# A change to a kernel

A Trainium2 kernel in raw Bass. Each change is traced through the code before it is run; then its result is given, and at the end why.

## The inputs

From the reference program:

~~~python
D_MODEL = 2048
BATCH = 1
SEQ = 512
DEPTH = 1
DEC_BATCH = 1
DEC_SEQ = 64
PAST_LEN = 512
CHUNK = 64
LEFT_CHUNKS = 8
ATT_WINDOW = LEFT_CHUNKS * CHUNK
BAND = ATT_WINDOW + CHUNK
D_ATT = D_MODEL // 2
D_SSM = D_MODEL - D_ATT
HEAD_DIM = 64
N_ATT_HEADS = D_ATT // HEAD_DIM
REL_CLIP = 2 * CHUNK
SSM_GROUP = 16
N_SSM_GROUPS = D_SSM // SSM_GROUP
SSM_STATE = 64
PEER_HEADS = 8
PEER_TOPK = 16
N_KEYS = 128
N_EXPERTS = N_KEYS * N_KEYS
PEER_DKEY = 256
PEER_DHALF = PEER_DKEY // 2
PEER_BLOCK = 128
DN_ALPHA = (2.0 * DEPTH) ** 0.25
DN_BETA = (8.0 * DEPTH) ** -0.25
LN_EPS = 1e-5
RMS_EPS = 1e-6
kernel_name = 'hybrid_stream_encoder_chunkattn_s5_peer_step'
~~~

The reference program's inputs, by name, type and shape:

~~~text
x_prompt: float32 [1, 512, 2048]
x_sample: float32 [1, 64, 2048]
cache_attn_k: float32 [1, 1, 512, 16, 64]
cache_attn_v: float32 [1, 1, 512, 16, 64]
state_ssm_re: float32 [1, 1, 64, 64]
state_ssm_im: float32 [1, 1, 64, 64]
w_in: float32 [1, 2048, 4096]
rel_bias: float32 [1, 16, 257]
norm_attn_g: float32 [1, 1024]
ssm_a_re: float32 [1, 64, 64]
ssm_a_im: float32 [1, 64, 64]
ssm_log_dt: float32 [1, 64]
ssm_b_re: float32 [1, 64, 64, 16]
ssm_b_im: float32 [1, 64, 64, 16]
ssm_c_re: float32 [1, 64, 16, 64]
ssm_c_im: float32 [1, 64, 16, 64]
ssm_d: float32 [1, 64, 16]
ssm_glu_w: float32 [1, 64, 16, 16]
ssm_glu_b: float32 [1, 64, 16]
norm_ssm_g: float32 [1, 1024]
w_out: float32 [1, 2048, 2048]
ln1_g: float32 [1, 2048]
ln1_b: float32 [1, 2048]
peer_wq: float32 [1, 2048, 2048]
peer_keys: float32 [1, 8, 2, 128, 128]
peer_u: float32 [1, 16384, 2048]
peer_v: float32 [1, 16384, 2048]
ln2_g: float32 [1, 2048]
ln2_b: float32 [1, 2048]
~~~

## The kernel

This version passes the check below. Parts that the changes do not touch are left out, as marked.

~~~python
import math
from contextlib import ExitStack
import numpy as np
import concourse.bass as bass
from concourse import mybir
F32 = mybir.dt.float32
U32 = mybir.dt.uint32
ALU = mybir.AluOpType
ACT = mybir.ActivationFunctionType
AX = mybir.AxisListType
P = 128
D = 2048
KT = D // P
TP, TS = 512, 64
T = TP + TS
CH = 64
H, DH = 16, 64
# ... lines 18 to 20 left out
BW = TP + P
GRP, SG, SN = 64, 16, 64
SL = 8
GP = GRP // 2
NW = SL + 1
PH, TOPK, NKEY = 8, 16, 128
KK = PH * TOPK
NA = TS + P
NB = T - NA
CA, CB = NA // SL, NB // SL
CSMP = TS // SL
TILES = [(TS, P), (0, TS), (NA, P), (NA + P, P), (NA + 2 * P, P)]
STEPS = [KK, KK // 2, KK, KK, KK]
NT = len(TILES)
# ... lines 35 to 41 left out
NE = 2 * KK
# ... lines 43 to 49 left out
C2 = float(np.float32(2 * math.pi - C1))
C3 = float(np.float32(2 * math.pi - C1 - C2))
PI_IN = 3.1415925
W_U, W_Q, W_K, W_V, W_MIX, W_WQ = 0, 8, 16, 24, 32, 48
N_UA, N_QA, N_KA, N_VA = 0, 8, 16, 24
# ... lines 55 to 59 left out
def slab_weight(n):
    for first, w, count in ((N_UA, W_U, 8), (N_QA, W_Q, 24), (N_MA, W_MIX, 16), (N_WA, W_WQ, 16), (N_VB, W_V, 8),
# ... lines 62 to 65 left out
ROWS = ([("u", 0, s) for s in range(STEPS[0])] + [("u", 1, s) for s in range(STEPS[1])]
        + [("v", 0, s) for s in range(STEPS[0])] + [("v", 1, s) for s in range(STEPS[1])]
        + [("u", 2, s) for s in range(KK)] + [("v", 2, s) for s in range(KK)]
        + [("v", 3, s) for s in range(KK)] + [("v", 4, s) for s in range(KK)])
R_V0 = STEPS[0] + STEPS[1]
R_V1 = R_V0 + STEPS[0]
R_U2 = R_V1 + STEPS[1]
R_V2 = R_U2 + KK
# ... lines 74 to 80 stand in the diff
    out = []
    for i in range(NR):
        free = [j for j in range(len(SLOT_FROM)) if i >= SLOT_FROM[j]]
        j = min(free, key=lambda j: (-1 if held[j] is None else held[j], j))
        turns[j] += 1
# ... lines 86 to 91 left out
UNITS = UNITS_A + UNITS_B
NUA, NUB = len(UNITS_A), len(UNITS_B)
PER = {0: 4, 1: 6}
class Chain:
# ... lines 96 to 101 left out
    def zero(self):
        if self.n:
            self.eng.sem_clear(self.sem)
        self.n = 0
def build(nc, a, o):
    ctx = ExitStack()
    with ctx:
        sem = lambda name: ctx.enter_context(nc.semaphore(name))
        arena = ctx.enter_context(nc.sbuf_tensor("arena", [P, 53120], F32))
        low = ctx.enter_context(nc.psum_tensor("low", [P, 2048], F32))
        acc = ctx.enter_context(nc.psum_tensor("acc", [P, 2048], F32))
        L = [low[:, 512 * j:512 * j + 512] for j in range(4)]
        def at(off, n, parts=P):
            return arena[0:parts, off:off + n]
        CONST, GWO, FO, WO, KO, VO, VSO, XO = 0, 768, 1792, 6656, 10752, 15360, 18432, 19456
        H1, H2, H3, H4, H5, H6, H7, H8 = 25600, 28672, 31744, 34880, 35904, 38080, 42176, 44224
        ident, ones, blk = (at(CONST + 128 * i, P) for i in range(3))
        iota = at(384, TOPK)
# ... lines 120 to 129 left out
        kT = at(KO, 8 * T).rearrange("p (m t) -> p m t", m=8)
        vA = at(VO, 8 * NA).rearrange("p (m t) -> p m t", m=8)
        vB = at(VO, 8 * NB).rearrange("p (m t) -> p m t", m=8)
        qA = at(46848, 8 * NA).rearrange("p (m t) -> p m t", m=8)
        qB = at(H3, 8 * NB).rearrange("p (m t) -> p m t", m=8)
        uPA = at(H7, 8 * NA).rearrange("p (m s c) -> p m s c", m=8, s=SL)
        uPB = at(H1, 8 * NB).rearrange("p (m s c) -> p m s c", m=8, s=SL)
        U8A = at(43712, GRP * CA).rearrange("p (g c) -> p g c", g=GRP)
# ... lines 138 to 152 stand in the diff
        tab = [at(H5 + 512 * j, 512) for j in range(4)]
        Tt = [t[:, 0:256].rearrange("p (g n) -> p g n", g=2) for t in tab]
        CAy = [t[:, 256:512].rearrange("p (r n) -> p r n", r=2) for t in tab]
        GTb = [t[:, 0:256] for t in tab]
# ... lines 157 to 167 left out
        StA = [at(H6 + 576 * j, 576) for j in range(2)]
        PTA = [at(H6 + 1152 + 320 * j, 320) for j in range(2)]
# ... lines 170 to 186 left out
        mixA = at(H4, KT * NA).rearrange("p (m t) -> p m t", m=KT)
# ... lines 188 to 191 left out
        x1s = [at(H8, D), at(H7, D), xhatB, xhatB, xhatB]
        lane = lambda ab, k: ab[k // 8][:, k % 8, :]
        catA, catB = (qA, tokA), (qB, tokB)
        half = lambda ab, c: ab[c // 2][:, 4 * (c % 2):4 * (c % 2) + 4, :]
        scored = [at(48384, D), at(H6, D), at(H6, D), at(KO + 6144, D), at(XO, D)]
        onehot = [at(50432, D)] + [at(H6 + D, D)] * 4
        idx = at(FO, 640).bitcast(U32)
        dots, wts = (at(FO + 640 + 640 * i, 640) for i in range(2))
        idxe = at(FO + 1920, NE).bitcast(U32)
        sh2 = at(FO + 2176, 256)
        hv = at(FO + 2432, 32)
        hi = at(FO + 2464, 32).bitcast(U32)
        i12 = at(FO + 2496, 256).rearrange("p (c h k) -> p c h k", c=2, h=PH)
        topv = at(FO + 2752, 128).rearrange("p (h k) -> p h k", h=PH)
        topp = at(FO + 2880, 128).bitcast(U32)
        pos2 = at(FO + 3008, 256)
        row = [at(FO + 3264 + 128 * i, 128) for i in range(2)]
        hs8 = at(FO + 3520, 8)
        bns = at(FO + 3528, 24).rearrange("p (a b) -> p a b", a=4)
        bna = at(FO + 3552, 2)
        lnr = at(FO + 3554, 2)
        cand, cand2 = (at(FO + 3556 + 256 * i, 256) for i in range(2))
        gl = at(FO + 4068, 128)
        rowg = [at(FO + 4196 + 128 * i, 128) for i in range(5)]
        assert 4196 + 640 <= 4864
        slot = [at(H8 + D * j, D) for j in range(4)] + [at(H7, D), at(H4, D)]
        ud = [at(WO + D * j, D).rearrange("p (k e) -> p k e", k=KT) for j in range(4)]
        astg = [at(H2 + D + NSD * j, NSD) for j in range(2)]
        vstage = at(H4, D)
        x1f = [at(KO + 6144, D), at(H6, D), at(KO + 4096, D), at(WO, D), at(WO + D, D)]
        vsum = [at(XO, D), at(H6 + D, D), at(H2, D)]
        lng2, lnb2 = lngB, lnbB
        uscrA = nc.dram_tensor("u_scratch_a", [1024, SL, CA], F32).ap()
        uscrB = nc.dram_tensor("u_scratch_b", [1024, SL, CB], F32).ap()
        yscrA = nc.dram_tensor("y_scratch_a", [1024, SL, CA], F32).ap()
        yscrB = nc.dram_tensor("y_scratch_b", [1024, SL, CB], F32).ap()
        kext = nc.dram_tensor("kernel_scratch", [GRP, SG, 15 * SG], F32).ap()
# ... lines 229 to 233 left out
        x1scr = nc.dram_tensor("x1_scratch", [NT, P, D], F32).ap()
# ... lines 235 to 268 left out
        keys_in, score_done, score_out = sem("keys_in"), sem("score_done"), sem("score_out")
        gx, ge, idx_ready = sem("gate_logits"), sem("gate_exp"), sem("idx_ready")
        placed = sem("x1_placed")
        got = [sem(f"row_got{j}") for j in range(len(SLOT_FROM))]
# ... lines 273 to 282 left out
        dve_chain, act_chain, pool_chain = sem("dve_chain"), sem("act_chain"), sem("pool_chain")
        block = ctx.enter_context(nc.Block())
        @block.sync
        def _(sp):
            def weights(first, count):
                for n in range(first, first + count):
                    if n >= 2:
                        sp.wait_ge(slab_done, n - 1)
                    sp.dma_start(wring[n % 2].rearrange("p k c -> p (k c)"), a["w"][slab_weight(n)]
                                 ).then_inc(w_in[n % 2], 16)
            def ca_store(g):
                sp.wait_ge(ca_built, g + 1)
                sp.dma_start(cscr[g], CAz[g % 4][:, :, SG:NW * SG]).then_inc(ca_stored[g % 4], 16)
# ... lines 296 to 314 left out
            def tokens(t, xin):
                t0, n = TILES[t]
                for r0 in range(0, P, n):
                    sp.dma_start(xin[r0:r0 + n], a["x_tok"][t0:t0 + n, :]).then_inc(xt_in, 16)
# ... lines 319 to 326 stand in the diff
                if g == 12:
                    sp.dma_start(xB, a["x_b"].rearrange("(k p) t -> p k t", p=P)).then_inc(xb_in, 16)
            ca_store(GP - 1)
            gt_store(GP - 1)
            weights(N_UB[0], 2)
# ... lines 332 to 342 left out
            sp.dma_start(o["v_t"].rearrange("(m p) t -> p m t", p=P)[:, :, 0:NA], vA).then_inc(kv_out, 16)
            for m in range(2, NPAIR):
                pair_in(0, m)
            weights(N_MA, 2)
# ... lines 347 to 353 left out
            weights(N_MA + 2, 16)
            sp.wait_ge(xin_free, 1)
            tokens(1, xinA)
            weights(N_WA, 16)
            weights(N_UB[4], 4)
            weights(N_VB, 4)
# ... lines 360 to 366 left out
            weights(N_VB + 4, 2)
            for g in range(GP):
                g_table(g)
            weights(N_VB + 6, 2)
# ... lines 371 to 373 left out
            weights(N_KB, 8)
            weights(N_QB, 2)
# ... lines 376 to 379 left out
            sp.wait_ge(y_stored[1], 16 * SL)
            sp.dma_start(yB, yscrB.rearrange("(m p) s c -> p m (s c)", p=P)).then_inc(y_moved[1], 16)
            weights(N_QB + 2, 6)
            sp.wait_ge(slab_out, N_QB)
            sp.dma_start(o["k_t"].rearrange("(m p) t -> p m t", p=P), kT).then_inc(kv_out, 16)
# ... lines 385 to 388 left out
            weights(N_MB, 2)
# ... lines 390 to 395 left out
            weights(N_MB + 2, 16)
# ... lines 397 to 399 left out
            weights(N_WB + 2, 14)
            sp.wait_ge(score_done, 4 * NT)
            sp.wait_ge(x1_stored, 16 * NT)
# ... lines 403 to 411 left out
            for j in range(EB):
                experts_in(j)
                if j >= 4:
                    products_out(j - 4)
                if j == 16:
                    sp.dma_start(lng2, a["ln2_g"].partition_broadcast(P)).then_inc(ln2_in, 16)
# ... lines 418 to 424 stand in the diff
            sp.dma_start(x1f[1][0:TS], x1scr[1, 0:TS, :]).then_inc(early_in, 16)
            sp.dma_start(vsum[1][0:TS], vscr[1, 0:TS, :]).then_inc(early_in, 16)
            sp.dma_start(vsum[2][0:TS], vscr[1, TS:P, :]).then_inc(early_in, 16)
            sp.wait_ge(ud_used, EB)
            for t in (3, 4):
                sp.dma_start(x1f[t], x1scr[t]).then_inc(late_in, 16)
            for k, t in enumerate((2, 0, 1, 3, 4)):
# ... lines 432 to 434 left out
            sp.wait_ge(outs, 16 * (NT + 1))
        @block.gpsimd
        def _(pool):
# ... lines 438 to 441 left out
            pool.dma_start(kext.rearrange("(g a) h n -> (a h) g n", a=8)[:, :, 0:7 * SG],
                           zer.rearrange("p (g n) -> p g n", g=8)).then_inc(zeros_stored, 16)
            pool.wait_ge(ext_stored, 16)
            shifted = bass.AP(tensor=escr.tensor, offset=P - 1, ap=[[EXT, H], [-1, P], [1, BW]])
            pool.dma_start(mscr, shifted).then_inc(mscr_made, 16)
            pool.wait_ge(zeros_stored, 16)
# ... lines 448 to 463 stand in the diff
                pairs = slice(GP // 2 * hf, GP // 2 * hf + GP // 2)
                for b in range(2):
                    pool.wait_ge(ke_stored[b], 16 * 8 * (hf + 1))
                for k in range(SL):
                    for g2 in range(2):
                        pool.dma_start(tscr.rearrange("a (k h) g n -> g k h a n", k=SL)[g2, k][:, pairs, :],
                                       kext.rearrange("(a g) h n -> g h a n", g=2)[g2, :, pairs, k * SG:k * SG + P]
                                       ).then_inc(t_made[hf], 16)
            pool.wait_ge(y_stored[0], 16 * SL)
            pool.dma_start(yA.rearrange("p (m n) -> p m n", m=8), yscrA.rearrange("(m p) s c -> p m (s c)", p=P)
                           ).then_inc(y_moved[0], 16)
# ... lines 475 to 487 stand in the diff
                else:
                    pool.wait_ge(v_stored, 32)
                pool.indirect_dma_start(
                    out=slot[j], out_offset=None, in_=a["peer_" + kind],
                    in_offset=bass.IndirectOffsetOnAxis(ap=idx[:, t * KK + s:t * KK + s + 1], axis=0)
                    ).then_inc(got[j], 16)
            def e_products(e):
# ... lines 495 to 497 left out
                pool.indirect_dma_start(
                    out=dots[:, 3 * KK + e:3 * KK + e + 1], out_offset=None, in_=ascr,
# ... lines 500 to 502 left out
                pool.dma_start(vscr[k], vstage).then_inc(v_stored, 16)
            for i in range(R_V3 - 16):
                gather(i)
                if i == R_V1 + 5:
# ... lines 507 to 513 stand in the diff
                gather(R_V3 - 16 + k)
                e_products(2 * k)
                e_products(2 * k + 1)
            for k in range(NE):
                gather(R_V3 + k)
# ... lines 519 to 521 left out
        def _(act):
            link = Chain(act, act_chain)
            for name, dst in (("a_re", are), ("a_im", aim), ("log_dt", ldt), ("h0_re", h0r), ("h0_im", h0i)):
                act.dma_start(dst, a[name]).then_inc(ssm_in, 16)
            for name, dst in (("b_re", Br), ("b_im", Bi), ("c_re", Cr), ("c_im", Ci)):
                act.dma_start(dst, a[name].rearrange("p (g h) -> p g h", g=GP)).then_inc(ssm_in, 16)
            act.dma_start(relb, a["rel_bias"]).then_inc(relb_in, 16)
            for name, dst in (("ident", ident), ("block", blk), ("iota", iota), ("ssm_d", dvec), ("glu_b", glub),
                              ("g_attn", gA), ("g_ssm", gS)):
                act.dma_start(dst, a[name]).then_inc(consts_in, 16)
# ... lines 532 to 539 left out
            def out_of(n, dst, src, scale=None):
                act.wait_ge(slab_done, n + 1)
                if scale is None:
                    nc.scalar.copy(dst, src).then_inc(slab_out, 1)
                else:
                    nc.scalar.activation(dst, src, ACT.Copy, scale=scale).then_inc(slab_out, 1)
            def u_out(n, m, dst, width):
                out_of(n, dst[:, m], L[n % 2][:, 0:width].rearrange("p (c s) -> p s c", s=SL))
            def u_round(group, uP, uscr, U8, count):
# ... lines 549 to 552 left out
                for k in range(SL):
                    act.dma_start(U8[k * SG:(k + 1) * SG],
                                  uscr.rearrange("(g h) s c -> s h g c", h=SG)[SL - 1 - k]).then_inc(u_moved[group], 16)
# ... lines 556 to 559 left out
                act.wait_ge(gtr, g + 1)
                if g >= 4:
                    act.wait_ge(s_done, g - 3)
                    act.wait_ge(gt_stored[g % 4], 16 * (g // 4))
                nc.scalar.copy(GT[g % 4], gtp[g % 2]).then_inc(gt_ready, 1)
# ... lines 565 to 574 stand in the diff
                if g >= 2:
                    act.wait_ge(ke_stored[g % 2], 16 * (g // 2))
                nc.scalar.copy(KE[g % 2].rearrange("p (g n) -> p g n", g=2),
                               acc[0:SG, 0:1024].rearrange("p (g n) -> p g n", g=2)[:, :, 0:P]
                               ).then_inc(k_out, 1)
# ... lines 580 to 584 left out
                act.dma_start(kext[2 * g:2 * g + 2].rearrange("g h n -> h g n")[:, :, 7 * SG:15 * SG],
# ... lines 586 to 598 left out
            def y_store(group, count, yscr, U8):
                act.wait_ge(y_out[group], count)
                for t in range(SL):
                    act.dma_start(yscr.rearrange("(g h) s c -> s h g c", h=SG)[t],
                                  U8[t * SG:(t + 1) * SG]).then_inc(y_stored[group], 16)
            y_store(0, 2, yscrA, U8A)
            def exp(u):
                b = u < NUA
                rows, keys = shape(u)
                S, stat = (StB, StA)[b][u % 2], (st, stA)[b][u % 2]
                act.wait_ge(mn_ready, u + 1)
                nc.scalar.activation(S[0:rows, 0:keys], S[0:rows, 0:keys], ACT.Exp, bias=stat[0:rows, 0:1],
                                     scale=-1.0, accum_out=stat[0:rows, 1:2]).then_inc(ex_done, 1)
# ... lines 612 to 614 left out
            def p_out(u):
                rows, keys = shape(u)
# ... lines 617 to 620 left out
                if rows == TS:
# ... lines 622 to 625 left out
            def o_copy(group, m):
                act.wait_ge(o_done, (0, NUA)[group] + PER[group] * (m + 1))
                if group == 0:
                    nc.scalar.copy(qA[:, m, :], L[(3, 0)[m % 2]][:, 0:NA]).then_inc(o_out, 1)
# ... lines 630 to 641 left out
            nc.scalar.activation(sqA, qA.rearrange("p m t -> p (m t)"), ACT.Square).then_inc(sq_ready, 1)
# ... lines 643 to 655 left out
            def slabs_out(first, count, dst, width):
                for i in range(count):
                    out_of(first + i, dst[:, i, :], L[(first + i) % 2][:, 0:width])
# ... lines 659 to 663 left out
            def ln1_out(t):
# ... lines 665 to 670 left out
                act.dma_start(x1scr[t], x1s[t]).then_inc(x1_stored, 16)
            def scores(t):
                src = acc if t < NGA else low
                if t == NT - 1:
                    act.wait_ge(x1_stored, 16 * NT)
# ... lines 676 to 678 left out
                ins.then_inc(score_out, 1)
# ... lines 680 to 682 left out
            def activated(t):
# ... lines 684 to 686 left out
                n = STEPS[t]
                nc.scalar.activation(gl[:, 0:n], dots[:, t * KK:t * KK + n], ACT.Gelu).then_inc(act_ready, 1)
            def chunk(q):
                act.wait_ge(e_got[q % 4], 16 * EC * (q // 4 + 1))
                act.wait_ge(wts_ready, max(NGU, NGU + q - 7))
                nc.scalar.activation(gl[:, EC * (q % 8):EC * (q % 8) + EC],
                                     dots[:, 3 * KK + EC * q:3 * KK + EC * q + EC], ACT.Gelu).then_inc(act_ready, 1)
# ... lines 694 to 720 left out
            for i in range(8):
                out_of(N_VB + i, vB[:, i, :], L[i % 2][:, 0:NB])
# ... lines 723 to 729 left out
            for i in range(8):
                out_of(N_KB + i, kT[:, i, NA:T], L[i % 2][:, 0:NB])
# ... lines 732 to 740 left out
            for i in range(8):
                out_of(N_QB + i, qB[:, i, :], L[i % 2][:, 0:NB], DH ** -0.5)
# ... lines 743 to 786 left out
            for i in range(8, 16):
                out_of(N_MB + i, mixB[:, i, :], L[i % 2][:, 0:NB])
            for t in range(NGA, NT):
# ... lines 790 to 792 left out
            for t in range(NGA, NT):
# ... lines 794 to 815 left out
        def _(dve):
            link = Chain(dve, dve_chain)
            tt, ts_, stt = nc.vector.tensor_tensor, nc.vector.tensor_scalar, nc.vector.scalar_tensor_tensor
# ... lines 819 to 823 left out
            link(nc.vector.tensor_copy(ext[:, 0:511], relb[:, 0:1].to_broadcast([H, 511])))
# ... lines 825 to 828 left out
            link(ts_(nr, th, 1.0 / (2 * math.pi), MAGIC, ALU.mult, ALU.add))
            link(ts_(nr, nr, -MAGIC, None, ALU.add))
            for c in (C1, C2, C3):
                link(stt(th, nr, -c, th, ALU.mult, ALU.add))
            link(ts_(rn, th, PI_IN, -PI_IN, ALU.min, ALU.max))
            link(ts_(tb, rn, -1.0, None, ALU.mult))
            link(tt(tb, tb, rn, ALU.max))
            ts_(tb, tb, -1.0, math.pi / 2, ALU.mult, ALU.add).then_inc(sq_r, 1)
            dve.wait_ge(trig, 3)
            w = lambda t, k: t[:, :, k]
            link(nc.vector.memset(w(Wr, 0), 1.0))
            link(nc.vector.memset(w(Wi, 0), 0.0))
            link(tt(w(Wr, 1), er, cosv, ALU.mult))
            link(tt(w(Wi, 1), er, sinv, ALU.mult))
            link(ts_(nr, w(Wr, 1), -1.0, None, ALU.add))
            link(tt(ta, are, are, ALU.mult))
            link(tt(tb, aim, aim, ALU.mult))
            link(tt(den, ta, tb, ALU.add))
            link(nc.vector.reciprocal(den, den))
            link(tt(ta, nr, are, ALU.mult))
            link(tt(tb, w(Wi, 1), aim, ALU.mult))
            link(tt(ta, ta, tb, ALU.add))
            link(tt(fr, ta, den, ALU.mult))
            link(tt(ta, w(Wi, 1), are, ALU.mult))
            link(tt(tb, nr, aim, ALU.mult))
            link(tt(ta, ta, tb, ALU.subtract))
            link(tt(fi, ta, den, ALU.mult))
            bch = lambda t: t.unsqueeze(2).to_broadcast([P, GP, SG])
            link(tt(tm[0], Br, bch(fr), ALU.mult))
            link(tt(tm[1], Bi, bch(fi), ALU.mult))
            link(tt(tm[2], Bi, bch(fr), ALU.mult))
# ... lines 860 to 865 stand in the diff
                link(tt(dr, ta, tb, ALU.subtract))
                link(tt(ta, ar, bi, ALU.mult))
                link(tt(tb, ai, br, ALU.mult))
                link(tt(di, ta, tb, ALU.add))
# ... lines 870 to 890 stand in the diff
            g_build(1)
            mp = lambda r, k: Mp[:, r, :, k]
            link(nc.vector.tensor_copy(mp(0, 0), w(Wr, SL)))
            link(nc.vector.tensor_copy(mp(1, 0), w(Wi, SL)))
            for k in range(7):
                times(mp(0, k + 1), mp(1, k + 1), mp(0, k), mp(1, k), mp(0, 0), mp(1, 0))
            link.zero()
            for g in range(2, GP):
                g_build(g)
            def local_steps(Hs, nb):
                full = [P, 2, GP, nb]
                sP, sQ = (scan[q][:, 0:2 * GP * nb].rearrange("p (r g b) -> p r g b", r=2, g=GP) for q in range(2))
                m8 = lambda r: Mp[:, r, :, 0].unsqueeze(1).unsqueeze(3).to_broadcast(full)
                col = lambda c: Hs[:, :, :, 1:].rearrange("p r g (b c) -> p r g b c", c=8)[:, :, :, :, c]
                for c in range(7):
# ... lines 906 to 908 left out
                    link(tt(nxt, nxt, sP, ALU.add))
                    link(tt(nxt[:, 0], nxt[:, 0], sQ[:, 1], ALU.subtract))
                    link(tt(nxt[:, 1], nxt[:, 1], sQ[:, 0], ALU.add))
                    yield
            def carried(Hs, b):
                full = [P, 2, GP, 8]
                sP, sQ = (scan[q].rearrange("p (r g k) -> p r g k", r=2, g=GP) for q in range(2))
                e = Hs[:, :, :, 8 * b:8 * b + 1].to_broadcast(full)
                dst = Hs[:, :, :, 8 * b + 1:8 * b + 9]
                link(tt(sP, e, Mp[:, 0].unsqueeze(1).to_broadcast(full), ALU.mult))
                link(tt(sQ, e, Mp[:, 1].unsqueeze(1).to_broadcast(full), ALU.mult))
                link(tt(dst, dst, sP, ALU.add))
                link(tt(dst[:, 0], dst[:, 0], sQ[:, 1], ALU.subtract))
                link(tt(dst[:, 1], dst[:, 1], sQ[:, 0], ALU.add))
# ... lines 923 to 930 left out
            dve.sem_inc(h_ready, 1)
            link.zero()
            dve.wait_ge(consts_in, 16 * 8)
            for m in range(8):
                ins = tt(GW[:, m, :].rearrange("p (g k) -> p g k", g=8),
                         glw[:, m, :].unsqueeze(1).to_broadcast([P, 8, SG]),
                         blk.rearrange("p (g k) -> p g k", g=8), ALU.mult)
            ins.then_inc(gw_ready, 1)
            def front(u):
# ... lines 940 to 950 left out
                if j < 0:
                    rows, keys, bias = TS, T, Mb[0:TS, hh, 0:T]
                else:
                    rows, keys, bias = P, P * (j + 1), Mb[:, hh, TP - P * j:BW]
                src = acc[0:rows, 1024 * (u % 2):1024 * (u % 2) + keys] if A else L[u % 2][:, 0:keys]
                nc.vector.tensor_tensor_reduce(S[0:rows, 0:keys], src, bias, -1.0, HIGHEST, ALU.add, ALU.min,
                                               accum_out=stat[0:rows, 0:1]).then_inc(mn_ready, 1)
            def back(u):
                A = u < NUA
                rows = TS if UNITS[u][2] < 0 else P
                stat, dg = (st, stA)[A][u % 2], (dgB, dgA)[A][u % 2]
                dve.wait_ge(ex_done, u + 1)
                link(nc.vector.reciprocal(stat[0:rows, 2:3], stat[0:rows, 1:2]))
                ts_(dg[0:rows, 0:rows], ident[0:rows, 0:rows], stat[0:rows, 2:3], None, ALU.mult).then_inc(p_ready, 1)
            front(0)
            for u in range(NUA):
# ... lines 967 to 969 left out
                if u == 23:
                    dve.wait_ge(y_moved[0], 16)
                    for m in range(8):
                        ym = yA[:, NA * m:NA * m + NA]
                        ins = stt(ym, uPA[:, m].rearrange("p s c -> p (s c)"), dvec[:, m:m + 1], ym, ALU.mult, ALU.add)
                    ins.then_inc(yd_ready, 1)
            link.zero()
# ... lines 977 to 980 left out
            for m in range(8):
                ins = stt(qA[:, m, :], qA[:, m, :], gA[:, m:m + 1], rsA[0], ALU.mult, ALU.mult)
# ... lines 983 to 985 left out
            for m in range(8):
                sc_ = lambda x: x.rearrange("p (s c) -> p s c", s=SL)
                ins = stt(tokA[:, m, :].rearrange("p (c s) -> p s c", s=SL), sc_(yA[:, NA * m:NA * m + NA]),
                          gS[:, m:m + 1], sc_(rsA[1]), ALU.mult, ALU.mult)
            ins.then_inc(cat_ready, 1)
            def ln1(t, xin, xhat, lng, lnb, src, between):
# ... lines 992 to 998 left out
                stt(xhat, xin, ALPHA, src[:, :], ALU.mult, ALU.add).then_inc(res_ready, 1)
                dve.wait_ge(res_ready, t + 1)
                dve.sem_inc(xin_free, 1)
# ... lines 1002 to 1009 left out
                stt(lnr[:, 1:2], bna[:, 0:1], -1.0, lnr[:, 0:1], ALU.mult, ALU.mult).then_inc(nb_ready, 1)
# ... lines 1011 to 1013 left out
                tt(x1s[t], xhat, lnb, ALU.add).then_inc(x1_ready, 1)
                dve.wait_ge(x1_ready, t + 1)
                link.zero()
# ... lines 1017 to 1022 left out
            def head(t, h):
# ... lines 1024 to 1026 left out
                link(nc.vector.tensor_copy(i12[:, :, h, :], hi.rearrange("p (c k) -> p c k", c=2)))
                cd = cand.rearrange("p (a b) -> p a b", a=TOPK)
                link(tt(cd, hv[:, 0:16].unsqueeze(2).to_broadcast([P, TOPK, TOPK]),
                        hv[:, 16:32].unsqueeze(1).to_broadcast([P, TOPK, TOPK]), ALU.add))
                top16(topv[:, h, :], topp[:, 16 * h:16 * h + 16], cand, cand2)
                link.zero()
            def decode(t, between):
                pu = pos2.bitcast(U32)
                link(nc.vector.tensor_scalar(pu[:, 0:KK], topp, 4, None, ALU.logical_shift_right))
                link(nc.vector.tensor_scalar(pu[:, KK:2 * KK], topp, 15, None, ALU.bitwise_and))
                link(nc.vector.tensor_copy(pos2, pu))
                full = [P, PH, TOPK, TOPK]
                eq = onehot[t]
                e4 = eq.rearrange("p (h k j) -> p h k j", h=PH, k=TOPK)
                for c in range(2):
                    pc = pos2[:, KK * c:KK * c + KK].rearrange("p (h k) -> p h k", h=PH)
                    link(tt(e4, pc.unsqueeze(3).to_broadcast(full),
                            iota.unsqueeze(1).unsqueeze(1).to_broadcast(full), ALU.is_equal))
                    between()
                    link(tt(e4, e4, i12[:, c].unsqueeze(2).to_broadcast(full), ALU.mult))
                    between()
                    link(nc.vector.reduce_sum(row[c], eq.rearrange("p (k j) -> p k j", j=TOPK), AX.X))
                    between()
                link(stt(idx[:, t * KK:(t + 1) * KK], row[0], float(NKEY), row[1], ALU.mult, ALU.add))
                if STEPS[t] < KK:
                    link(nc.vector.tensor_copy(idx[TS:P, t * KK:t * KK + STEPS[t]],
                                               idx[TS:P, t * KK + STEPS[t]:(t + 1) * KK]))
                if t >= NGU:
                    flat = pos2[:, 0:KK]
# ... lines 1056 to 1064 stand in the diff
                rv = rowg[t].rearrange("p (h k) -> p h k", h=PH)
                dve.wait_ge(ge, t + 1)
                link(nc.vector.reduce_sum(hs8, rv, AX.X))
                link(nc.vector.reciprocal(hs8, hs8))
                link(tt(wts[:, t * KK:(t + 1) * KK].rearrange("p (h k) -> p h k", h=PH), rv,
                        hs8.unsqueeze(2).to_broadcast([P, PH, TOPK]), ALU.mult))
                if STEPS[t] < KK:
                    link(nc.vector.tensor_copy(wts[TS:P, t * KK:t * KK + STEPS[t]],
                                               wts[TS:P, t * KK + STEPS[t]:(t + 1) * KK]))
                link.zero()
            def weighted(t):
                n = STEPS[t]
                dve.wait_ge(act_ready, t + 1)
                wv_ = wts[:, t * KK:t * KK + n]
                link(tt(wv_, wv_, gl[:, 0:n], ALU.mult))
                dve.sem_inc(wts_ready, 1)
            def weighted_chunk(q):
                dve.wait_ge(act_ready, NGU + q + 1)
                wv_ = wts[:, 3 * KK + EC * q:3 * KK + EC * q + EC]
                link(tt(wv_, wv_, gl[:, EC * (q % 8):EC * (q % 8) + EC], ALU.mult))
                dve.sem_inc(wts_ready, 1)
            def place(t, src):
                link(nc.vector.tensor_copy(acc[:, :], src))
                dve.sem_inc(placed, 1)
            def one_row(i):
                kind, t, s = ROWS[i]
                j, turn, _ = PLACE[i]
                if kind == "u" and s == 0 and t:
                    if t == 2:
                        dve.wait_ge(x1p_in, 16)
                    place(t, x1s[1] if t == 1 else x1f[2])
                if kind == "v" and s == 0 and t < NGU:
                    weighted(t)
                if t >= NGU and s % EC == 0:
                    weighted_chunk((t - NGU) * (KK // EC) + s // EC)
                if i == R_V3:
                    dve.wait_ge(a_out, EB)
                dve.wait_ge(got[j], 16 * turn)
                if kind == "u":
                    stt(slot[j], slot[j], 1.0, acc[:, :], ALU.mult, ALU.mult,
                        accum_out=dots[:, t * KK + s:t * KK + s + 1]).then_inc(used, 1)
                    if s == STEPS[t] - 1:
                        dve.wait_ge(used, i + 1)
                        dve.sem_inc(dots_ready, 1)
                    return
                wv_ = wts[:, t * KK + s:t * KK + s + 1]
                two = t >= NGU
                held = low[:, :] if two and s % 2 else acc[:, :]
                if s < (2 if two else 1):
                    ts_(held, slot[j], wv_, None, ALU.mult).then_inc(used, 1)
                else:
                    dve.wait_ge(used, i - 1 if two else i)
                    stt(held, slot[j], wv_, held, ALU.mult, ALU.add).then_inc(used, 1)
                if s < STEPS[t] - 1:
                    return
                dve.wait_ge(used, i + 1)
                if t < NGA:
# ... lines 1122 to 1124 left out
                    dve.sem_inc(staged, 1)
                elif t == 2:
                    link(stt(x1f[2], x1f[2], ALPHA, acc[:, :], ALU.mult, ALU.add))
                else:
                    if t == NGU:
                        dve.wait_ge(late_in, 32)
                    link(stt(x1f[t], x1f[t], ALPHA, acc[:, :], ALU.mult, ALU.add))
                    link(tt(x1f[t], x1f[t], low[:, :], ALU.add))
            order = iter(range(NR))
            at_row = [0]
            def rows(n=1):
                for _ in range(n):
                    at_row[0] += 1
                    one_row(next(order))
            def rows_to(i):
                rows(i - at_row[0])
            def ln2(k, t, between):
# ... lines 1142 to 1151 left out
                stt(lnr[0:n, 1:2], bna[0:n, 0:1], -1.0, lnr[0:n, 0:1], ALU.mult, ALU.mult).then_inc(nb2, 1)
                between()
                dve.wait_ge(xh2, k + 1)
                link(tt(y, y, lng2[0:n], ALU.mult))
                tt(y, y, lnb2[0:n], ALU.add).then_inc(y_ready, 1)
                dve.wait_ge(y_ready, k + 1)
                link.zero()
            nothing = lambda: None
# ... lines 1160 to 1172 stand in the diff
            decode(1, rows)
            rows(2)
            dve.wait_ge(s_out, GP + 8)
            link(nc.vector.tensor_copy(HsB[:, :, :, 0], hcar))
            for _ in local_steps(HsB, CB // 8):
                rows()
            for b in range(CB // 8):
                carried(HsB, b)
                rows()
            link(nc.vector.tensor_copy(last[:, 0], HsB[:, :, :, CB]))
            dve.sem_inc(h_ready, 1)
            link.zero()
# ... lines 1185 to 1189 left out
            for m in range(8):
                ym = yB[:, NB * m:NB * m + NB]
                ins = stt(ym, uPB[:, m].rearrange("p s c -> p (s c)"), dvec[:, m:m + 1], ym, ALU.mult, ALU.add)
                if m % 4 == 3:
                    if m == 7:
                        ins.then_inc(yd_ready, 1)
                    rows()
            rows_to(104)
            for m in range(8):
# ... lines 1199 to 1201 left out
                if m % 2:
                    rows()
            rows(2)
            dve.wait_ge(rt_done, 3)
            link(nc.vector.reciprocal(rsB, rsB))
            for m in range(8):
                ins = stt(tokB[:, m, :].rearrange("p (c s) -> p s c", s=SL), sc_(yB[:, NB * m:NB * m + NB]),
                          gS[:, m:m + 1], sc_(rsB), ALU.mult, ALU.mult)
            link(ins)
            dve.sem_inc(rs_used, 1)
            dve.sem_inc(cat_ready, 1)
            link.zero()
            front(NUA)
            for v in range(NUB):
# ... lines 1216 to 1218 left out
                rows()
                back(u)
                rows()
            rows(2)
            dve.wait_ge(rt_done, 4)
            link(nc.vector.reciprocal(rsB, rsB))
            for m in range(8):
                ins = stt(qB[:, m, :], qB[:, m, :], gA[:, m:m + 1], rsB, ALU.mult, ALU.mult)
            link(ins)
            dve.sem_inc(cat_ready, 1)
            link.zero()
            rows(64)
            for t in range(NGA, NT):
                ln1(t, xinB, xhatB, lngB, lnbB, low, rows)
                rows(2)
            rows(60)
            dve.wait_ge(keys_in, 48)
            dve.wait_ge(score_out, 3)
            left = max(0, R_U2 - at_row[0] - 8)
            for h in range(PH):
                rows(min(left // PH, 4))
                head(2, h)
            decode(2, rows)
            rows_to(R_U2 + 4)
            gate(2)
            dve.wait_ge(score_out, 5)
            for t in (3, 4):
                for h in range(PH):
                    rows(5)
                    head(t, h)
                decode(t, rows)
                rows(8)
                if t == 3:
                    gate(3)
            rows(16)
            gate(4)
            rows_to(R_V3)
            dve.wait_ge(ln2_in, 32)
            ln2(0, 2, nothing)
            dve.wait_ge(early_in, 80)
            link(stt(x1f[0], x1f[0], ALPHA, vsum[0], ALU.mult, ALU.add))
            s0 = slice(0, TS)
            link(stt(x1f[1][s0], x1f[1][s0], ALPHA, vsum[1][s0], ALU.mult, ALU.add))
            link(tt(x1f[1][s0], x1f[1][s0], vsum[2][s0], ALU.add))
            ln2(1, 0, rows)
            ln2(2, 1, rows)
            rows_to(R_V4 + 17)
            ln2(3, 3, rows)
            rows_to(NR)
            ln2(4, 4, nothing)
        @block.tensor
        def _(pe):
            mm = nc.tensor.matmul
            def slab(n, rhs, width):
                pe.wait_ge(w_in[n % 2], 16 * (n // 2 + 1))
                if n >= 2:
                    pe.wait_ge(slab_out, n - 1)
                for k in range(KT):
                    ins = mm(L[n % 2][:, 0:width], wring[n % 2][:, k, :], rhs(k), start=k == 0, stop=k == KT - 1)
                ins.then_inc(slab_done, 1)
            xa, xb = (lambda k: xA[:, k, :]), (lambda k: xB[:, k, :])
            pe.wait_ge(xa_in, 16)
            for m in range(8):
                slab(N_UA + m, xa, NA)
            pe.wait_ge(consts_in, 16 * 8)
            def g_turn(g):
# ... lines 1285 to 1287 left out
                for r in range(2):
                    ins = nc.tensor.transpose(gtp[g % 2][:, P * r:P * r + P],
                                              Gb[g % 2][:, r].rearrange("p k h -> p (k h)"), ident)
                ins.then_inc(gtr, 1)
# ... lines 1292 to 1299 stand in the diff
                if g:
                    pe.wait_ge(k_out, g)
                for g2 in range(2):
                    dst = acc[0:SG, 512 * g2:512 * g2 + P]
                    for r in range(2):
                        ins = mm(dst, Gb[g % 2][hf(g2), r, 0, :], CAz[g % 4][hf(g2), r, 0:P], start=r == 0, stop=r == 1)
                ins.then_inc(k_done, 1)
                pe.wait_ge(gt_ready, g + 1)
                pe.wait_ge(u_moved[0], 16 * SL)
# ... lines 1309 to 1319 left out
            for m in range(NPAIR):
                nc.tensor.transpose(acc[:, P * m:P * m + P], vA[:, m, TS:NA], ident)
                ins = nc.tensor.transpose(acc[0:TS, 1024 + P * m:1024 + P * m + P], vA[:, m, 0:TS], ident)
            ins.then_inc(vt_done, 1)
            pe.wait_ge(xb_in, 16)
            for q in range(2):
                slab(N_UB[q], xb, NB)
            pe.wait_ge(vt_out, 1)
            pe.wait_ge(h_ready, 1)
            def y_pair(group, g, dst, U8, Hs, width):
                pe.wait_ge(y_in[g % 4], 32 * (g // 4 + 1 + 8 * group))
                for g2 in range(2):
                    d = dst[g2]
# ... lines 1333 to 1340 left out
            def score(u):
# ... lines 1342 to 1348 left out
                if j < 0:
                    sc = acc[0:TS, 1024 * (u % 2):1024 * (u % 2) + T]
                    mm(sc[:, 0:TP], qA[hf(hh), m, 0:TS], cK[b][hf(hh)], start=True, stop=True)
                    ins = mm(sc[:, TP:T], qA[hf(hh), m, 0:TS], kT[hf(hh), m, 0:TS], start=True, stop=True)
                elif j == 0:
                    ins = mm(acc[:, 1024 * (u % 2):1024 * (u % 2) + P], qA[hf(hh), m, TS:NA], kT[hf(hh), m, TS:NA],
                             start=True, stop=True)
                else:
                    n = P * (j + 1)
                    ins = mm(L[u % 2][:, 0:n], qB[hf(hh), m, P * (j - 1):P * j], kT[hf(hh), m, TS:TS + n],
# ... lines 1359 to 1426 left out
            def residual(t, mix, base, dst):
                t0, n = TILES[t]
                for f in range(KT):
                    cols = mix[:, f, t0 - base:t0 - base + n]
                    ins = nc.tensor.transpose(dst[0:n, P * f:P * f + P], cols, ident)
                    if n < P:
                        ins = mm(dst[n:P, P * f:P * f + P], cols, ident, start=True, stop=True)
                ins.then_inc(mt_done, 1)
            def turned(t, banks):
                pe.wait_ge(x1_ready, t + 1)
                for c in range(4):
                    if 4 * t + c >= 2:
                        pe.wait_ge(x1t_out, 4 * t + c - 1)
                    for q in range(4):
                        f = 4 * c + q
                        ins = nc.tensor.transpose(banks[c % 2][:, P * q:P * q + P], x1s[t][:, P * f:P * f + P], ident)
                    ins.then_inc(x1t_done, 1)
            def scores(t, qp, base, keys, dst):
                t0, n = TILES[t]
                if t:
                    pe.wait_ge(score_out, t)
                for c in range(4):
                    for q in range(4):
                        for r0 in range(0, P, n):
                            ins = mm(dst[r0:r0 + n, 512 * c + P * q:512 * c + P * q + P],
# ... lines 1452 to 1477 left out
            pe.wait_ge(u_moved[1], 16 * SL)
# ... lines 1479 to 1553 left out
            pe.wait_ge(x1t_out, 4 * NT)
# ... lines 1555 to 1560 left out
            pe.wait_ge(score_out, NT)
# ... lines 1562 to 1572 left out
def _layouts(i):
    f = {k: np.asarray(v) for k, v in i.items()}
    tok = np.concatenate([f["x_sample"][0], f["x_prompt"][0]], axis=0)
    slab = lambda w: w.reshape(KT, P, -1, P).transpose(2, 1, 0, 3).reshape(-1, P, D)
# ... lines 1577 to 1624 left out
~~~

## The check

Each version is built for the chip and then run in the instruction-level simulator with its race detector on. The run must end, and the outputs must be finite and agree with the reference within bounds. A version can fail by a data race, a semaphore race, a deadlock, NaN or inf, wrong values, a read of memory that it has not written, or a refusal by the build. The simulator fills memory that was never written with NaN and refuses most reads of bytes that still belong to an earlier tile. The race detector takes semaphore waits and drains, with what follows from them, as order. Queue order serves between TensorE's matmuls and transposes, except in the row-tile case below; on another engine it does not order a compute instruction's write after an earlier compute instruction's read, whatever the distance. It also counts as data races, when nothing orders them, two engines on one PSUM bank and 32-partition quadrant, reads included; two matmuls from different row tiles of one tiling mode into one bank and quadrant; and two Pool instructions in which different Q7 cores both read or both write the same 16 partitions, the cores being counted from each operand's start partition. A wait on an engine's compute instruction covers its earlier compute instructions. Most reads of SBUF or PSUM bytes last written under another tensor's name are refused, padding included.

## Change 1, to the kernel above

~~~diff
--- before.py
+++ after.py
@@ -74,7 +74,7 @@
 R_V3 = R_V2 + KK
 R_V4 = R_V3 + KK
 NR = len(ROWS)
-SLOT_FROM = [0, 0, 0, 0, STEPS[0] + 6, R_U2 + 16]
+SLOT_FROM = [0, 0, TOPK, TOPK, STEPS[0] + 6, R_U2 + 16]
 def ring():
     held = [None] * len(SLOT_FROM)
     turns = [0] * len(SLOT_FROM)
@@ -138,15 +138,17 @@
         U8B = at(H2, GRP * CB).rearrange("p (g c) -> p g c", g=GRP)
         HsA = at(45248, 2 * GP * (CA + 1)).rearrange("p (r g c) -> p r g c", r=2, g=GP)
         HsB = at(H3, 2 * GP * (CB + 1)).rearrange("p (r g c) -> p r g c", r=2, g=GP)
-        Br, Bi, Cr, Ci = (at(H6 + 512 * i, 512).rearrange("p (g h) -> p g h", g=GP) for i in range(4))
-        Wr, Wi, NWi = (at(H6 + 2048 + 288 * i, 288).rearrange("p (g k) -> p g k", g=GP) for i in range(3))
-        sm = [at(H6 + 2912 + 32 * i, 32) for i in range(30)]
+        NBi, Br, Bi, Cr, Ci = (at(H6 + 512 * i, 512).rearrange("p (g h) -> p g h", g=GP) for i in range(5))
+        BrBi, NBiBr = (at(H6 + o_, 1024).rearrange("p (r g h) -> p r g h", r=2, g=GP) for o_ in (512, 0))
+        Wr, NWi, NWr, Wi = (at(H6 + 2560 + 288 * i, 288).rearrange("p (g k) -> p g k", g=GP) for i in range(4))
+        WrNWi, NWiNWr = (at(H6 + 2560 + 288 * i, 576).rearrange("p (r g k) -> p r g k", r=2, g=GP) for i in range(2))
+        sm = [at(H4 + 32 * i, 32) for i in range(30)]
         (are, aim, ldt, h0r, h0i, dt, er, th, rn, cosv, sinv, nr, den, fr, fi, ta, tb) = sm[:17]
         Mp = at(52480, 512).rearrange("p (r g k) -> p r g k", r=2, g=GP)
         Gb = [at(FO + 256 * j, 256).rearrange("p (r k h) -> p r k h", r=2, k=SL) for j in range(2)]
         CAz = [at(FO + 512 + 288 * j, 288).rearrange("p (r n) -> p r n", r=2) for j in range(4)]
-        tD = [at(FO + 1664 + 128 * j, 128).rearrange("p (k h) -> p k h", k=SL) for j in range(2)]
-        tP = [at(FO + 1920 + 144 * j, 144).rearrange("p (k h) -> p k h", k=NW) for j in range(2)]
+        tD = [at(FO + 3744 + 256 * j, 256).rearrange("p (r k h) -> p r k h", r=2, k=SL) for j in range(2)]
+        tP = [at(FO + 4256 + 288 * j, 288).rearrange("p (r k h) -> p r k h", r=2, k=NW) for j in range(2)]
         GT = [at(FO + 2208 + 256 * j, 256) for j in range(4)]
         KE = [at(FO + 3232 + 256 * j, 256, SG) for j in range(2)]
         scan = [at(H4 + 512 * j, 512) for j in range(2)]
@@ -319,8 +321,8 @@
             sp.dma_start(xA, a["x_a"].rearrange("(k p) t -> p k t", p=P)).then_inc(xa_in, 16)
             weights(0, 8)
             for g in range(GP):
-                if g < 24:
-                    weights(N_QA + g, 1)
+                if g % 4 < 3:
+                    weights(N_QA + 3 * (g // 4) + g % 4, 1)
                 if g:
                     ca_store(g - 1)
                     gt_store(g - 1)
@@ -418,7 +420,7 @@
                     sp.dma_start(lnb2, a["ln2_b"].partition_broadcast(P)).then_inc(ln2_in, 16)
             for j in range(EB - 4, EB):
                 products_out(j)
-            sp.wait_ge(idx_ready, NT)
+            sp.wait_ge(idx_ready, PH + NT - 1)
             sp.wait_ge(v_stored, 32)
             sp.dma_start(x1f[0], x1scr[0]).then_inc(early_in, 16)
             sp.dma_start(vsum[0], vscr[0]).then_inc(early_in, 16)
@@ -448,16 +450,14 @@
             pool.sem_inc(bias_done, 1)
             pool.wait_ge(tables, 1)
             for g in range(GP):
-                wv = lambda t: t[:, g, :].unsqueeze(2).to_broadcast([P, NW, SG])
-                cvv = lambda t: t[:, g, :].unsqueeze(1).to_broadcast([P, NW, SG])
+                wv = lambda t: t[:, :, g, :].unsqueeze(3).to_broadcast([P, 2, NW, SG])
+                cvv = lambda t: t[:, g, :].unsqueeze(1).unsqueeze(1).to_broadcast([P, 2, NW, SG])
                 if g >= 4:
                     pool.wait_ge(k_done, g - 3)
                     pool.wait_ge(ca_stored[g % 4], 16 * (g // 4))
-                for r, (w1, c1, w2, c2) in enumerate(((Wr, Cr, NWi, Ci), (NWi, Cr, Wr, Ci))):
-                    link(nc.gpsimd.tensor_tensor(tP[0], wv(w1), cvv(c1), ALU.mult))
-                    link(nc.gpsimd.tensor_tensor(tP[1], wv(w2), cvv(c2), ALU.mult))
-                    link(nc.gpsimd.tensor_tensor(CAz[g % 4][:, r, :].rearrange("p (k h) -> p k h", k=NW), tP[0], tP[1],
-                                                 ALU.add if r == 0 else ALU.subtract))
+                nc.gpsimd.tensor_tensor(tP[0], wv(WrNWi), cvv(Cr), ALU.mult)
+                link(nc.gpsimd.tensor_tensor(tP[1], wv(NWiNWr), cvv(Ci), ALU.mult))
+                link(nc.gpsimd.tensor_tensor(CAz[g % 4].rearrange("p r (k h) -> p r k h", k=NW), tP[0], tP[1], ALU.add))
                 pool.sem_inc(ca_built, 1)
                 link.zero()
             for hf in range(2):
@@ -475,13 +475,18 @@
             def gather(i):
                 kind, t, s = ROWS[i]
                 j, turn, before = PLACE[i]
-                if s == 0 and kind == "u" or i == R_V3 or i == R_V4:
-                    pool.wait_ge(idx_ready, t + 1)
+                if i < KK:
+                    if s % TOPK == 0:
+                        pool.wait_ge(idx_ready, s // TOPK + 1)
+                elif s == 0 and kind == "u" or i == R_V3 or i == R_V4:
+                    pool.wait_ge(idx_ready, PH + t)
                 if before is not None:
                     pool.wait_ge(used, before + 1)
                 elif j < 4:
                     pool.wait_ge(placed, 1)
                     pool.wait_ge(x1_stored, 32)
+                    if j >= 2:
+                        pool.wait_ge(idx_ready, PH)
                 elif j == 4:
                     pool.wait_ge(placed, 2)
                     pool.wait_ge(x1_stored, 32)
@@ -507,7 +512,7 @@
                     sum_store(0)
                 if i == R_U2 + 5:
                     sum_store(1)
-            pool.wait_ge(idx_ready, NT)
+            pool.wait_ge(idx_ready, PH + NT - 1)
             for b in range(2):
                 pool.wait_ge(a_st[b], 16 * EB // 2)
             for k in range(16):
@@ -565,10 +570,10 @@
             act.wait_ge(bias_done, 1)
             g_out(0)
             for g in range(GP):
-                if g < 24:
-                    n = N_QA + g
-                    dst = qA[:, g] if g < 8 else kT[:, g - 8, 0:NA] if g < 16 else vA[:, g - 16]
-                    out_of(n, dst, L[n % 2][:, 0:NA], DH ** -0.5 if g < 8 else None)
+                if g % 4 < 3:
+                    i = 3 * (g // 4) + g % 4
+                    dst = qA[:, i] if i < 8 else kT[:, i - 8, 0:NA] if i < 16 else vA[:, i - 16]
+                    out_of(N_QA + i, dst, L[(N_QA + i) % 2][:, 0:NA], DH ** -0.5 if i < 8 else None)
                 if g + 1 < GP:
                     g_out(g + 1)
                 act.wait_ge(k_done, g + 1)
@@ -860,6 +865,7 @@
             link(tt(tm[3], Br, bch(fi), ALU.mult))
             link(tt(Br, tm[0], tm[1], ALU.subtract))
             link(tt(Bi, tm[2], tm[3], ALU.add))
+            link(ts_(NBi, Bi, -1.0, None, ALU.mult))
             def times(dr, di, ar, ai, br, bi):
                 link(tt(ta, ar, br, ALU.mult))
                 link(tt(tb, ai, bi, ALU.mult))
@@ -870,21 +876,19 @@
             for k in range(1, SL):
                 times(w(Wr, k + 1), w(Wi, k + 1), w(Wr, k), w(Wi, k), w(Wr, 1), w(Wi, 1))
             link(ts_(NWi, Wi, -1.0, None, ALU.mult))
+            link(ts_(NWr, Wr, -1.0, None, ALU.mult))
             link(nc.vector.tensor_copy(HsA[:, 0, :, 0], h0r))
             link(nc.vector.tensor_copy(HsA[:, 1, :, 0], h0i))
             dve.sem_inc(tables, 1)
             link.zero()
             def g_build(g):
-                wv = lambda t: t[:, g, 0:SL].unsqueeze(2).to_broadcast([P, SL, SG])
-                bv = lambda t: t[:, g, :].unsqueeze(1).to_broadcast([P, SL, SG])
+                wv = lambda t: t[:, g, 0:SL].unsqueeze(1).unsqueeze(3).to_broadcast([P, 2, SL, SG])
+                bv = lambda t: t[:, :, g, :].unsqueeze(2).to_broadcast([P, 2, SL, SG])
                 if g >= 2:
                     dve.wait_ge(k_done, g - 1)
-                link(tt(tD[0], wv(Wr), bv(Br), ALU.mult))
-                link(tt(tD[1], wv(Wi), bv(Bi), ALU.mult))
-                link(tt(Gb[g % 2][:, 0], tD[0], tD[1], ALU.subtract))
-                link(tt(tD[0], wv(Wr), bv(Bi), ALU.mult))
-                link(tt(tD[1], wv(Wi), bv(Br), ALU.mult))
-                link(tt(Gb[g % 2][:, 1], tD[0], tD[1], ALU.add))
+                tt(tD[0], wv(Wr), bv(BrBi), ALU.mult)
+                link(tt(tD[1], wv(Wi), bv(NBiBr), ALU.mult))
+                link(tt(Gb[g % 2], tD[0], tD[1], ALU.add))
                 dve.sem_inc(g_built, 1)
                 link.zero()
             g_build(0)
@@ -1056,9 +1060,28 @@
                     link(stt(flat, row[0], float(NKEY), row[1], ALU.mult, ALU.add))
                     link(ts_(idxe[:, KK * (t - NGU):KK * (t - NGU) + KK], flat, float(NSD),
                              tokoff[:, t - NGU:t - NGU + 1], ALU.mult, ALU.add))
+                logits(t)
+                dve.sem_inc(idx_ready, 1)
+                link.zero()
+            def logits(t):
                 tt(rowg[t].rearrange("p (h k) -> p h k", h=PH), topv, topv[:, :, 0:1].to_broadcast([P, PH, TOPK]),
                    ALU.subtract).then_inc(gx, 1)
                 dve.wait_ge(gx, t + 1)
+            def decode_head(t, h):
+                pu = pos2.bitcast(U32)
+                tp = topp[:, TOPK * h:TOPK * h + TOPK]
+                nc.vector.tensor_scalar(pu[:, 0:TOPK], tp, 4, None, ALU.logical_shift_right)
+                link(nc.vector.tensor_scalar(pu[:, TOPK:2 * TOPK], tp, 15, None, ALU.bitwise_and))
+                link(nc.vector.tensor_copy(pos2[:, 0:2 * TOPK], pu[:, 0:2 * TOPK]))
+                full = [P, 2, TOPK, TOPK]
+                eq = onehot[t][:, 0:2 * TOPK * TOPK]
+                e4 = eq.rearrange("p (c k j) -> p c k j", c=2, k=TOPK)
+                link(tt(e4, pos2[:, 0:2 * TOPK].rearrange("p (c k) -> p c k", c=2).unsqueeze(3).to_broadcast(full),
+                        iota.unsqueeze(1).unsqueeze(1).to_broadcast(full), ALU.is_equal))
+                link(tt(e4, e4, i12[:, :, h, :].unsqueeze(2).to_broadcast(full), ALU.mult))
+                link(nc.vector.reduce_sum(row[0][:, 0:2 * TOPK], eq.rearrange("p (k j) -> p k j", j=TOPK), AX.X))
+                link(stt(idx[:, t * KK + TOPK * h:t * KK + TOPK * h + TOPK], row[0][:, 0:TOPK], float(NKEY),
+                         row[0][:, TOPK:2 * TOPK], ALU.mult, ALU.add))
                 dve.sem_inc(idx_ready, 1)
                 link.zero()
             def gate(t):
@@ -1160,13 +1183,15 @@
             ln1(0, xinA, xhatA, lngA, lnbA, acc, nothing)
             ln1(1, xinA, xhatA, lngA, lnbA, acc, nothing)
             dve.wait_ge(keys_in, 32)
-            dve.wait_ge(score_out, 1)
+            dve.wait_ge(score_out, 2)
+            place(0, x1s[0])
             for h in range(PH):
                 head(0, h)
-                if h == 3:
-                    dve.wait_ge(score_out, 2)
-                    place(0, x1s[0])
-            decode(0, nothing)
+                decode_head(0, h)
+                if h:
+                    rows(2)
+            logits(0)
+            link.zero()
             for h in range(PH):
                 rows(2)
                 head(1, h)
@@ -1292,8 +1317,8 @@
             hf = lambda g2: slice(64 * g2, 64 * g2 + 64)
             g_turn(0)
             for g in range(GP):
-                if g < 24:
-                    slab(N_QA + g, xa, NA)
+                if g % 4 < 3:
+                    slab(N_QA + 3 * (g // 4) + g % 4, xa, NA)
                 if g + 1 < GP:
                     g_turn(g + 1)
                 pe.wait_ge(ca_built, g + 1)
~~~

### Trace

1. The hunks, in order.
   - `SLOT_FROM` opens slots 2 and 3 at row 16.
   - The tables at H6 become NBi, Br, Bi, Cr, Ci, Wr, NWi, NWr, Wi with paired views. `sm` moves to H4, and `tD` and `tP` double and move to FO+3744.
   - SP, ACT and PE spread the 24 A slabs over `g % 4 < 3`.
   - SP and Pool wait for `PH + NT - 1` on `idx_ready`.
   - Pool builds CAz in three instructions.
   - `gather` has new `idx_ready` thresholds.
   - DVE adds NBi and NWr and builds Gb in three instructions.
   - `logits` is split out and `decode_head` is added.
   - Tile 0 places x1 first, then decodes per head with rows between.

2. Space. H6 = 38080. Five 512-wide tables end at 40640 and four 288-wide ones at 41792, below H7 = 42176. `sm` takes 34880 to 35840, below H5 = 35904. Inside FO, KE ends at 3232+512 = 3744; `tD` takes 3744 to 4256 and `tP` 4256 to 4832, under 4864. The printed early FO buffers (Gb, CAz, GT, KE) do not meet them. The late ones (cand2, gl, rowg) belong to the retrieval phase, after the tables are consumed.

3. Does `sm` collide with `scan`, also at H4? `scan` covers 34880 to 35904, so it does overlap. The last users of `sm` are `ta`, `tb` in the `times(mp…)` loop, and every instruction there is linked; `local_steps` comes later on the same engine. h0r and h0i were copied to HsA under `link`. ACT's trigonometric work is awaited by `dve.wait_ge(trig, 3)`. The printed overlap is therefore ordered. Where `tm`, `zer`, `ext` and `cK` lie is left out.

4. Paired views. In the order NBi, Br, Bi, offset 512 gives (Br, Bi) and offset 0 gives (NBi, Br). In the order Wr, NWi, NWr, Wi, `WrNWi` starts at 2560 and `NWiNWr` at 2848. Gb r=0 is Wr·Br + Wi·(−Bi), and r=1 is Wr·Bi + Wi·Br, which equal the old forms. CAz r=0 is Wr·Cr + NWi·Ci; r=1 is NWi·Cr + NWr·Ci, equal to NWi·Cr − Wr·Ci. NBi is written under `link` before g_build, and NWr under `link` before `dve.sem_inc(tables, 1)`, for which Pool waits.

5. Operand shapes. `wv` on Pool is [P,2,9,16] with r step 288, k step 1 and h step 0; `cvv` is [P,2,9,16]. DVE's are [P,2,8,16]. Three free dims also occur in the old decode's `e4`, and all operands are in SBUF, so GpSimd's lack of PSUM access does not bite.

6. Is the unlinked first multiply a race? `tP[0]` has no increment, but the linked `tP[1]` follows it on the same engine. A wait on an engine's compute instruction covers its earlier compute instructions, so the add sees both. The next trip's write of `tP[0]` follows the linked add. The Trainium skill's GPSIMD page warns that consecutive Pool instructions do not order the Q7 cores among themselves; here every operand starts at partition 0, so each core keeps to its own 16 partitions, and the wait stands before the dependent add. The same reasoning settles `tD` on DVE. Overwriting Gb[g%2] still needs `k_done ≥ g−1`, which is after pair g−2's matmuls; CAz keeps its `k_done` and `ca_stored` waits.

7. Slab schedule. g=0,1,2 give 0,1,2; g=3 is skipped; g=4 gives 3; g=16 gives 12; g=30 gives 23; g=31 is skipped. All 24 come in order, and all three engines use the same formula. At g=4 SP waits for slab index 1, finished in trip 1. The L bank on ACT is `(N_QA + i) % 2`, matching PE's `n % 2`. No cycle appears: slab n needs the evacuation of n−2, from an earlier trip.

8. Counts of `idx_ready`. Tile 0 gives 8 increments; tiles 1 to 4 give one each, so 9, 10, 11, 12. `PH + t` is 9 for t=1, 11 at R_V3 and 12 at R_V4; `PH + NT - 1` = 12. For i<128 the thresholds are 1 to 8 at s = 0, 16, …, 112. Each `sem_inc` follows the linked write of idx.

9. Slots. Rows 0 to 15 alternate between slots 0 and 1; row 16 takes slot 2 and row 17 slot 3, both with `before` None. Slot 0 is 44224 to 46272, which is x1s[0]; slot 1 ends at 48320; slot 2 is 48320 to 50368; slot 3 ends at 52416. scored[0] is 48384 to 50432 and onehot[0] starts at 50432, so only slots 2 and 3 meet them. Can a gather overwrite scored[0] while heads run? `if j >= 2: pool.wait_ge(idx_ready, PH)` holds it until head 7 is decoded. For slot 0, `placed ≥ 1` follows the linked copy of x1s[0], and `x1_stored ≥ 32` covers its store. Slot 1 lies over old qA and HsA; `placed` now follows `score_out ≥ 2`, which is behind the A mix and scores. The order that the old `idx_ready` wait added concerned only DVE's own heads and decode.

10. Is there a deadlock in the early rows? Seven `rows(2)` calls consume rows 0 to 13, all with head-0 indices. Gather 16 stalls until count 8, but no row past 13 is asked for before that. Moving `score_out ≥ 2` ahead of the heads closes no cycle in the printed lines, since the old first three heads signalled no other engine. `place(0)` writes acc after ACT read scores 0 and 1 from it.

11. `decode_head`. The shift and mask are covered by the second one's link; then come the copy, is_equal, multiply, reduce of 512 into row[0][:, 0:32], and the combination, all linked. `i12[:, :, h, :].unsqueeze(2)` broadcasts to [P,2,16,16], giving index c·16+k, as `row[0]` is read. Rows in flight touch slots 0 and 1, acc and dots, disjoint from pos2 (FO+3008) and row; of idx their gathers read only head 0's 16 columns, which the later heads do not write. `logits(0)` reads topv before head(1,0) rewrites it and awaits gx ≥ 1.

12. Row budget. Now 14, then 16 with tile 1's heads, 6 in decode(1), 2, then 7 and 6 in the scan steps: 51, and 53 after yB, plus any rows in hidden lines. At `rows_to(104)` the count is 104 with or without the shift, so later counts are unchanged.

13. Weighing. No printed line gives a fault. The riskiest new access is the early gather into slots over live tile-0 buffers, closed by `pool.wait_ge(idx_ready, PH)` and `pool.wait_ge(placed, 1)`. The remaining doubt is hidden buffers at H4 or FO+3744 early in the run, where a data race would be the form. The forecast is a pass.

Verdict before the run: it passes the check (chance of passing: 76 in 100).

### Result

The version passed the check. It also gave the right result on a Trainium2 chip.

## Why change 1 passed

A near version failed with a data race:

~~~text
RaceCondition: Single-core race (core 0)
WRITE(arena) without proper synchronization with prior op READ(arena) which is DVE instruction #493, but this WRITE is only synchronized with DVE instructions through #491. The current op is SDMA packets on SWDGE queue 0 (qPoolDynamic) engines 0,1,2,3,4,5,6,7,8,9,10,11,12,13,14,15 (#38 on engine 0).
Prior Instruction I-8938 : DVE MaxIndex wait:S[dve_chain]>=1 out=[dt.uint32@arena_set+4256:[[53120, 128], [1, 8]]] in=[dt.float32@arena_set+4224:[[53120, 128], [1, 8]], dt.float32@arena_set+48640:[[53120, 128], [1, 128]]]  update:S[dve_chain]++1
[cut]
~~~

From that version to this one:

~~~diff
--- before.py
+++ after.py
@@ -75,5 +75,5 @@
 R_V4 = R_V3 + KK
 NR = len(ROWS)
-SLOT_FROM = [0, 0, 0, 0, STEPS[0] + 6, R_U2 + 16]
+SLOT_FROM = [0, 0, TOPK, TOPK, STEPS[0] + 6, R_U2 + 16]
 def ring():
     held = [None] * len(SLOT_FROM)
@@ -486,4 +486,6 @@
                     pool.wait_ge(placed, 1)
                     pool.wait_ge(x1_stored, 32)
+                    if j >= 2:
+                        pool.wait_ge(idx_ready, PH)
                 elif j == 4:
                     pool.wait_ge(placed, 2)
@@ -1188,5 +1190,5 @@
                 decode_head(0, h)
                 if h:
-                    rows(3)
+                    rows(2)
             logits(0)
             link.zero()
~~~

The most fragile place is the early gather into slots 2 and 3, which lie over tile 0's live buffers. Slot 2 covers 48320 to 50368 and `scored[0]` covers 48384 to 50432; slot 3 covers 50368 to 52416 and with it all but the last 64 words of `onehot[0]`.

The near version opened all four slots at row 0, and the gather for row 2 needed only `idx_ready` at 1, reached once head 0 was decoded. The message names a DVE `MaxIndex` reading 128 values at 48640, which is 48384 + 256, so head 1's scores, against a write by SWDGE packets. The write is likely row 2's gather into slot 2. It was synchronised only through DVE #491, and the read is #493.

Here `pool.wait_ge(idx_ready, PH)` holds the first use of slots 2 and 3 until head 7 is decoded. Opening them at `TOPK` lets rows 0 to 15 use slots 0 and 1. Seven `rows(2)` consume 14 rows; seven `rows(3)` would pass row 16 before count 8 and hang (not run).

The deciding rule comes from the checker's message: a DMA write needs a wait that covers the earlier DVE read. Before the change the single `idx_ready` increment came after tile 0's whole decode.

The trace in hindsight. Step 9 decided it, quoting the `idx_ready` wait and asking about `scored[0]`; step 10 ruled out the hang with 14 rows.

Step 10 miscounts in "the old first three heads signalled no other engine": the old `place(0, x1s[0])` came after `head(0, 3)`, so four heads preceded it. The conclusion stands.

The other numbers recount correctly: 35840, 41792, 4832, the `idx_ready` totals 9 to 12, and, in the printed lines, 51 then 53 rows. Step 2's list of late buffers leaves out `cand`, at FO+3556 to FO+3812, which also meets `tD`; it belongs to the same retrieval phase. Step 3 left the places of `tm`, `zer`, `ext` and `cK` open, and step 10's claim on `acc` rests partly on left-out score lines. The pass settles these and the doubt at H4 and FO+3744 for the simulator, and the chip result was also right.

To carry over. When one completion signal is split into per-head signals, check every consumer that relied on the old single signal for buffer reuse as well as for data, and count how many rows may be demanded before the last signal.
